# A change to a kernel

A Trainium2 kernel in Tile. Each change is traced through the code before it is run; then its result is given, and at the end why.

## The inputs

From the reference program:

~~~python
D_MODEL = 1024
BATCH = 1
SEQ = 128
DEPTH = 1
DEC_BATCH = 1
DEC_SEQ = 512
PAST_LEN = 128
GRID_W = 64
N_HEADS = 8
HEAD_DIM = 64
V_DIM = 2 * HEAD_DIM
D_ATTN = N_HEADS * 2 * HEAD_DIM
N_POOL_GROUPS = 4
POOL_WINDOWS = (2, 4, 8, 16)
D_POOL = D_MODEL // 2
POOL_GROUP_DIM = D_POOL // N_POOL_GROUPS
D_FF = 2816
CONV_W = 3
ROPE_BASE = 10000.0
Q_BLOCK = 128
EPS = 1e-6
D_IN = D_POOL + 3 * D_ATTN + 2 * D_MODEL
kernel_name = "hybrid_pool_diffattn_prefix_dit_step"
_drawn_inputs = setup_inputs
def setup_inputs(seed: int = 0) -> dict:
    key = jax.random.key(seed)
    ks = jax.random.split(key, 26)
    nrm = jax.random.normal
    f32 = jnp.float32
    return {
        "x_prompt": nrm(ks[0], (BATCH, SEQ, D_MODEL), f32),
        "x_sample": nrm(ks[1], (DEC_BATCH, DEC_SEQ, D_MODEL), f32),
        "cache_k": nrm(ks[2], (DEC_BATCH, DEPTH, PAST_LEN, N_HEADS, 2, HEAD_DIM), f32),
        "cache_v": nrm(ks[3], (DEC_BATCH, DEPTH, PAST_LEN, N_HEADS, V_DIM), f32),
        "c": nrm(ks[4], (DEC_BATCH, D_MODEL), f32),
        "c_ctx": nrm(ks[5], (D_MODEL,), f32),
        "w_ada": nrm(ks[6], (DEPTH, D_MODEL, 6 * D_MODEL), f32) * D_MODEL ** -0.5,
        "b_ada": nrm(ks[7], (DEPTH, 6 * D_MODEL), f32) * 0.01,
        "w_in": nrm(ks[8], (DEPTH, D_MODEL, D_IN), f32) * D_MODEL ** -0.5,
        "w_pool": nrm(ks[9], (DEPTH, N_POOL_GROUPS, POOL_GROUP_DIM, POOL_GROUP_DIM), f32) * POOL_GROUP_DIM ** -0.5,
        "pool_scale": 1.0 + 0.1 * nrm(ks[10], (DEPTH, D_POOL), f32),
        "w_proj_a": nrm(ks[11], (DEPTH, D_POOL, D_MODEL), f32) * D_POOL ** -0.5,
        "w_proj_b": nrm(ks[12], (DEPTH, D_ATTN, D_MODEL), f32) * D_ATTN ** -0.5,
        "w_out": nrm(ks[13], (DEPTH, D_MODEL, D_MODEL), f32) * D_MODEL ** -0.5,
        "lam_q1": nrm(ks[14], (DEPTH, HEAD_DIM), f32) * 0.1,
        "lam_k1": nrm(ks[15], (DEPTH, HEAD_DIM), f32) * 0.1,
        "lam_q2": nrm(ks[16], (DEPTH, HEAD_DIM), f32) * 0.1,
        "lam_k2": nrm(ks[17], (DEPTH, HEAD_DIM), f32) * 0.1,
        "subln_w": 1.0 + 0.1 * nrm(ks[18], (DEPTH, V_DIM), f32),
        "norm1_w": 1.0 + 0.1 * nrm(ks[19], (DEPTH, D_MODEL), f32),
        "norm2_w": 1.0 + 0.1 * nrm(ks[20], (DEPTH, D_MODEL), f32),
        "w_ffn_in": nrm(ks[21], (DEPTH, D_MODEL, 2 * D_FF), f32) * D_MODEL ** -0.5,
        "ffn_conv_w": nrm(ks[22], (DEPTH, CONV_W, D_FF), f32) * CONV_W ** -0.5,
        "ffn_conv_b": nrm(ks[23], (DEPTH, D_FF), f32) * 0.01,
        "w_ffn_out": nrm(ks[24], (DEPTH, D_FF, D_MODEL), f32) * D_FF ** -0.5,
        "final_norm_w": 1.0 + 0.1 * nrm(ks[25], (D_MODEL,), f32),
    }
def setup_inputs(seed=0):
    import zlib
    import numpy as np
    out = dict(_drawn_inputs(seed))
    spreads = {}
    factors = {'b_ada': 3.771,
     'lam_q1': 200.0,
     'ffn_conv_b': 8.0,
     'cache_k': 3.519,
     'cache_v': 3.011,
     'lam_q2': 5.131}
    for name, (base, spread) in spreads.items():
        noise = np.random.default_rng([zlib.crc32(name.encode()), seed]).standard_normal(out[name].shape)
        drawn = base * np.exp(spread * noise) if base else spread * noise
        out[name] = __import__('jax').numpy.asarray(drawn.astype(out[name].dtype))
    for name, factor in factors.items():
        out[name] = (out[name] * factor).astype(out[name].dtype)
    return out
~~~

## The kernel

This version passes the check below. Parts that the changes do not touch are left out, as marked.

~~~python
import math
from contextlib import ExitStack
import numpy as np
import concourse.bass as bass
import concourse.tile as tile
from concourse import mybir
from concourse._compat import with_exitstack
from concourse.masks import make_identity
F32 = mybir.dt.float32
F32R = mybir.dt.float32r
AF = mybir.ActivationFunctionType
ALU = mybir.AluOpType
AX = mybir.AxisListType
PSUM = bass.MemoryType.PSUM
P = 128
D = 1024
KD = D // P
LAT = 512
PRO = 128
TOK = LAT + PRO
HALF = TOK // 2
NT = TOK // P
NH = 8
HD = 64
NG = 4
FF = 2816
NF = FF // P
GRID_W = 64
EPS = 1e-6
LAM_INIT = 0.8 - 0.6 * math.exp(-0.3 * 0)
COL_U, COL_Q, COL_K, COL_V, COL_G = 0, 512, 1536, 2560, 3584
V_C, V_CC, V_N1, V_N2, V_PS, V_CW, V_CB, V_SUB, V_END = 0, 8, 16, 24, 32, 36, 102, 124, 125
def shape_constants():
    inv = 10000.0 ** (-np.arange(16, dtype=np.float32) / np.float32(16))
    inv = inv.astype(np.float32)
    t = np.arange(LAT)
    pos = np.stack([(t // GRID_W), (t % GRID_W)]).astype(np.float32)
    cos = np.ones((P, LAT), np.float32)
    sin = np.zeros((P, LAT), np.float32)
    for p in range(P):
        axis, half, fr = (p % 64) // 32, (p % 32) // 16, p % 16
        ang = pos[axis] * inv[fr]
        cos[p] = np.cos(ang)
        sin[p] = np.sin(ang) * (1.0 if half else -1.0)
    rc = np.ones((1, NG, 2, 8), np.float32)
    for g in range(NG):
        h = 2 ** g
        rc[0, g, 0, :h] = 1.0 / (np.arange(h) + h)
        rc[0, g, 1, :h - 1] = 1.0 / (2 * h - 1 - np.arange(h - 1))
    sel5 = np.zeros((5, 2), np.float32)
    sel5[[0, 1, 4], 0] = 1.0
    sel5[[2, 3, 4], 1] = 1.0
    pick = np.zeros((40, NH, P), np.float32)
    pick[np.arange(NH), np.arange(NH), :] = 1.0
    pick[32 + np.arange(NH), np.arange(NH), :] = 1.0
    return {"k_cos": cos, "k_sin": sin, "k_rc": rc.reshape(1, NG * 16), "k_sel5": sel5,
            "k_pick": pick.reshape(40, NH * P)}
@with_exitstack
def trunk_kernel(ctx: ExitStack, tc: tile.TileContext, a: dict, o: list):
# ... lines 60 to 72 left out
    def x_rows(t):
        return x_s[t * P:(t + 1) * P, :] if t < 4 else x_p
    def y_rows(t):
        return y_sample[t * P:(t + 1) * P, :] if t < 4 else y_prompt
    const = ctx.enter_context(tc.tile_pool(name="const", bufs=1))
    wpool = ctx.enter_context(tc.tile_pool(name="wpool", bufs=4))
    res = ctx.enter_context(tc.tile_pool(name="res", bufs=1))
    psS = ctx.enter_context(tc.tile_pool(name="psS", bufs=2, space=PSUM))
    psP = ctx.enter_context(tc.tile_pool(name="psP", bufs=1, space=PSUM))
    psB = ctx.enter_context(tc.tile_pool(name="psB", bufs=2, space=PSUM))
    turn = [0]
    def bankS(name):
        return psS.tile([P, 2, 512], F32, tag="S", name=name)
    def bankP(name):
        return psP.tile([P, 2, 512], F32, tag="P", name=name)
    def bank2(name):
        turn[0] += 1
        return bankP(name) if turn[0] % 3 == 0 else bankS(name)
    def bank1(name):
        return psB.tile([P, 512], F32, tag="B", name=name)
    def f(ap):
        return ap.bitcast(F32)
    def two(ap):
        return ap.rearrange("p (b n) -> p b n", b=2)
    def wload(src, shape, name, eng=nc.vector):
        n = shape[0] * shape[1]
        raw = wpool.tile([P, 1024], F32, tag="raw", name=f"raw_{name}", bufs=3)
        rv = raw[:, :n]
        nc.sync.dma_start(rv.rearrange("p (a b) -> p a b", a=shape[0]), src)
        hi = wpool.tile([P, 1024], F32R, tag="whi", name=f"whi_{name}")
        lo = wpool.tile([P, 1024], F32R, tag="wlo", name=f"wlo_{name}")
        nc.scalar.copy(hi[:, :n], rv)
        eng.tensor_tensor(lo[:, :n], rv, f(hi[:, :n]), ALU.subtract)
        return (hi[:, :n].rearrange("p (a b) -> p a b", a=shape[0]),
                lo[:, :n].rearrange("p (a b) -> p a b", a=shape[0]))
    def wcols(w, c0, ncol, k0, nk, name, eng=nc.vector):
        src = w[k0 * P:(k0 + nk) * P, c0:c0 + ncol].rearrange("(k p) n -> p k n", p=P)
        return wload(src, (nk, ncol), name, eng)
    pinned = [False]
    def pin(ins):
        if pinned[0]:
            tc.keep_in_program_order(ins)
    def mm(out, s, m, start, stop):
        pin(nc.tensor.matmul(out, s, m, start=start, stop=stop))
    def tr(out, x):
        pin(nc.tensor.transpose(out, x, ident))
    def mm3(out, sh, sl, mh, ml, start, stop):
        mm(out, sh, mh, start, False)
        mm(out, sh, ml, False, False)
        mm(out, sl, mh, False, stop)
    def proj(ps, w, act, nk, c0=0, halves=(0, 1)):
        (wh, wl), (ah, al) = w, act
        for k in range(nk):
            for i, (s, m) in enumerate(((wh, ah), (wh, al), (wl, ah))):
                for b in halves:
                    mm(ps[:, b, :HALF], s[:, k, c0:c0 + P], m[:, k, b * HALF:(b + 1) * HALF],
                       k == 0 and i == 0, k == nk - 1 and i == 2)
    def proj_steps(ps, w, act):
        (wh, wl), (ah, al) = w, act
        for k in range(KD):
            for i, (x, m) in enumerate(((wh, ah), (wh, al), (wl, ah))):
                for b in range(2):
                    mm(ps[:, b, :HALF], x[:, k, :], m[:, k, b * HALF:(b + 1) * HALF],
                       k == 0 and i == 0, k == KD - 1 and i == 2)
            if k < KD - 1:
                yield
    ident = const.tile([P, P], F32, tag="ident", name="ident")
    make_identity(nc, ident)
    eps = const.tile([P, 1], F32, tag="eps", name="eps")
    nc.vector.memset(eps, EPS)
    one = const.tile([P, 1], F32, tag="one", name="one")
    nc.vector.memset(one, 1.0)
    onerow = const.tile([P, 15], F32R, tag="onerow", name="onerow")
    nc.vector.tensor_scalar(onerow, ident[:, 0:1].to_broadcast([P, 15]), 0.0, None, ALU.mult)
    nc.vector.tensor_copy(onerow[:, 7:8], one)
    ones = const.tile([P, P], F32R, tag="ones", name="ones")
    nc.vector.tensor_copy(ones, one.to_broadcast([P, P]))
    sel5 = const.tile([5, 2], F32, tag="sel5", name="sel5")
    vcol = const.tile([P, V_END], F32, tag="vcol", name="vcol")
    sc = const.tile([P, 2, KD], F32, tag="silu", name="silu")
    cst = const.tile([P, KD, 4], F32R, tag="cst", name="cst")
    rcp = const.tile([P, NG, 2, 8], F32, tag="rcp", name="rcp")
    neglam = const.tile([P, 1], F32, tag="neglam", name="neglam")
    sub8 = const.tile([P, 1], F32, tag="sub8", name="sub8")
    modc = {n: const.tile([P, KD, 2], F32, tag=n, name=n) for n in ("sc1", "sh1", "sc2", "sh2")}
    hT = [res.tile([P, KD, TOK], F32R, tag=f"r{i}", name=f"hT{i}") for i in range(2)]
    def put_shift(dst, ps, js):
        pin(nc.vector.tensor_copy(dst[:, js, :], ps))
    def put_scale(dst, v0, ps, js):
        w = vcol[:, v0 + js.start:v0 + js.stop].unsqueeze(2).to_broadcast([P, js.stop - js.start, 2])
        pin(nc.vector.scalar_tensor_tensor(dst[:, js, :], ps, 1.0, w, ALU.add, ALU.mult))
    def put(which, ps, js):
        if which in ("sh1", "sh2"):
            put_shift(modc[which], ps, js)
        else:
            put_scale(modc[which], V_N1 if which == "sc1" else V_N2, ps, js)
    def ada_acc(pool, col, hf, name):
        c0 = col + hf * 512
        acc = pool.tile([P, 2, 512], F32, tag="acc", name=f"acc_{name}{hf}", bufs=2)
        nc.gpsimd.memset(acc, 0.0)
        for c in range(2):
            nc.sync.dma_start(acc[0:1, c, :], b_ada[:, c0:c0 + 512])
        for u in range(4):
            raw = wpool.tile([P, 2, 512], F32, tag="raw", name=f"raw_{name}{hf}{u}", bufs=3)
# ... lines 177 to 182 left out
    def acc_split(acc, name):
        hi = wpool.tile([P, 2, 512], F32R, tag="whi", name=f"bh_{name}")
        lo = wpool.tile([P, 2, 512], F32R, tag="wlo", name=f"bl_{name}")
        nc.scalar.copy(hi, acc)
        nc.vector.tensor_tensor(lo, acc, f(hi), ALU.subtract)
        return hi, lo
    def acc_rows(acc, i, ps):
        for n, x in enumerate(acc_split(acc, f"n2{i}")):
            for c in range(2):
                r = 2 * i + c
                mm(ps[:8, :], onerow[:, 7 - r:15 - r], x[:, c, :], i + n + c == 0, i + n + c == 5)
    def rows_cols(pool, ps):
        rows = pool.tile([8, 512], F32, tag="n2rows", name="n2rows", bufs=1)
        nc.vector.tensor_copy(rows, ps[:8, :])
        yield
        yield
        pc = bank1("pc_n2")
        for j in range(4):
            pin(nc.tensor.transpose(pc[:, j * 8:(j + 1) * 8], rows[:, j * P:(j + 1) * P], ident[:8, :8]))
        cols = pc[:, :32].rearrange("p (j w h c) -> p w h j c", w=2, h=2, c=2)
        for w, which in enumerate(("sh2", "sc2")):
            for hf in range(2):
                put(which, cols[:, w, hf], slice(hf * 4, hf * 4 + 4))
    def acc_bcast(acc, dst, cols, name):
        hi, lo = acc_split(acc, name)
        for c in range(2):
            pb = bank1(f"pb_{name}{c}")
            mm(pb, ones, hi[:, c, :], True, False)
            mm(pb, ones, lo[:, c, :], False, True)
            nc.scalar.copy(dst[c][:, cols], pb)
            if c == 0:
                yield
    def rstd_of(pool, ss, name, n=1):
        r = pool.tile([P, n], F32, tag="rstd", name=f"rstd_{name}", bufs=4)
        nc.scalar.activation(r, ss, AF.Sqrt, bias=eps, scale=1.0 / D)
        nc.vector.reciprocal(r, r)
        return r
    with tc.tile_pool(name="boot", bufs=1, reuse_waits="tile") as boot:
        chunks = [(which, col, q) for q in range(4) for which, col in (("sh1", 0), ("sc1", D))]
        XT_ACT = (0, 1, 2, 3)
        H_POOL = (7,)
        BOOT = ("n0 i0 n1 x0 i1 n2 x1 y0 i2 n3 x2 n4 i3 a00 y1 i4 y2 x3 a01 y3 d10 x4 d11 l10 r0 s0 l11 c0 a10 z0 u0 "
                "y4 v d20 a11 r1 l20 c1 d21 u1 a20 h0 l21 d30 m0 a21 h1 t0 l30 k0 r2 s2 q0 m1 d31 z2 a30 t1 d40 c2 "
                "l31 k1 d41 l40 q1 a31 l41 d50 w0 r3 l50 c3 d51 w1 u2 u3 l51 h2 a50 a40 h3 m2 a51 t2 d60 a41 m3 r5 "
                "d61 l60 k2 c5 r4 l61 s1 q2 c4 d70 z1 u5 t3 w2 d71 u4 l70 k3 h4 a60 l71 a70 h5 m4 a61 t4 a71 m5 r6 "
                "c6 k4 r7 c7 u6 t5 q3 u7 h6 w3 k5 h7 m6 q4 t6 w4 m7 k6 t7 q5 w5 q6 w6 k7 q7 w7 ")
        pinned[0] = True
        vc_ = boot.tile([16, P], F32, tag="vc", name="vc")
        vr = boot.tile([V_END - 16, P], F32, tag="vr", name="vr")
# ... lines 232 to 234 left out
        for t in range(NT):
            xn.append(boot.tile([P, D], F32, tag="xn", name=f"xn{t}", bufs=NT))
            nc.sync.dma_start(xn[t], x_rows(t))
        for ap, r0 in ((a["norm1_w"], V_N1), (a["norm2_w"], V_N2), (a["pool_scale"], V_PS),
                       (a["ffn_conv_b"], V_CB), (a["subln_w"], V_SUB)):
            n = ap.shape[-1] // P
            pin(nc.gpsimd.dma_start(vr[r0 - 16:r0 - 16 + n, :], ap.rearrange("o (r p) -> (o r) p", p=P)))
        pin(nc.gpsimd.dma_start(vr[V_CW - 16:V_CW - 16 + 3 * NF, :],
                                a["ffn_conv_w"].rearrange("o j (r p) -> (o j r) p", p=P)))
        pin(nc.gpsimd.dma_start(sel5, a["k_sel5"]))
        araw, arow = {}, {}
        def ada_load(which, col, q):
            c0 = col + q * 256
            for u in range(2):
                r = boot.tile([P, 4, 256], F32, tag="araw", name=f"araw_{which}{q}{u}", bufs=16)
                nc.sync.dma_start(r, w_ada[4 * u * P:(4 * u + 4) * P, c0:c0 + 256].rearrange("(k p) n -> p k n", p=P))
                araw[which, q, u] = r
        def w_load(i):
            raw = wraw[i] = wpool.tile([P, 1024], F32, tag="raw", name=f"raw_first{i}", bufs=3)
            if i == 2:
                nc.sync.dma_start(raw.rearrange("p (k n) -> p k n", n=P),
                                  w_in[:, COL_Q + P:COL_Q + 2 * P].rearrange("(k p) n -> p k n", p=P))
                return
            to = raw.rearrange("p (k j n) -> p k j n", j=2, n=P)
            for j, col in enumerate((COL_Q, COL_K)):
                nc.sync.dma_start(to[:, :, j, :],
                                  w_in[4 * i * P:4 * (i + 1) * P, col:col + P].rearrange("(k p) n -> p k n", p=P))
        for which, col, q in chunks:
            arow[which, q] = boot.tile([5, 256], F32, tag="rows", name=f"rows_{which}{q}", bufs=8)
            pin(nc.gpsimd.dma_start(arow[which, q][4:5, :], b_ada[:, col + q * 256:col + q * 256 + 256]))
        wraw = {}
        for n, ch in enumerate(chunks):
# ... lines 267 to 269 left out
        warm = boot.tile([P, 2], F32, tag="warm", name="warm")
# ... lines 271 to 276 left out
        cck = boot.tile([P, KD, 4], F32, tag="cck", name="cck")
        nc.vector.memset(cck, 0.0)
        nc.vector.tensor_copy(cck.rearrange("p k (c z) -> p z k c", z=2)[:, 0, :, :], sc.rearrange("p c k -> p k c"))
        for c in range(2):
            nc.vector.tensor_copy(cst[:, :, 2 * c], sc[:, c, :])
            nc.vector.tensor_tensor(cst[:, :, 2 * c + 1], sc[:, c, :], f(cst[:, :, 2 * c]), ALU.subtract)
        xT = res.tile([P, KD, TOK], F32, tag="r2", name="xT")
        SS, TURN, SPLIT, SUM, STEP, FIRST = {}, {}, {}, {}, {}, {}
        def x_square(t):
            junk = boot.tile([P, D], F32, tag="junk", name=f"junk{t}")
            SS[t] = boot.tile([P, 1], F32, tag="ss", name=f"ss{t}", bufs=NT)
            pin(nc.scalar.activation(junk, xn[t], AF.Square, accum_out=SS[t]))
            pin(nc.scalar.activation(SS[t], SS[t], AF.Sqrt, bias=eps, scale=1.0 / D))
        def x_norm(t):
            pin(nc.vector.reciprocal(SS[t], SS[t]))
            pin(nc.vector.tensor_scalar(xn[t], xn[t], SS[t], None, ALU.mult))
        def x_turn(t):
            TURN[t] = bankS(f"pt{t}")
            for j in range(KD):
                tr(TURN[t][:, j // 4, (j % 4) * P:(j % 4 + 1) * P], xn[t][:, j * P:(j + 1) * P])
        def x_out(t):
            dst, src = xT[:, :, t * P:(t + 1) * P], TURN[t].rearrange("p b (j n) -> p (b j) n", j=4)
            pin(nc.scalar.copy(dst, src) if t in XT_ACT else nc.vector.tensor_copy(dst, src))
        def vectors():
            pv2 = bankP("pv2")[:, 0, :]
            pin(nc.tensor.transpose(pv2[:, :V_END - 16], vr, ident[:V_END - 16, :V_END - 16]))
            pin(nc.vector.tensor_copy(vcol[:, 16:], pv2[:, :V_END - 16]))
            pin(nc.vector.tensor_scalar(sub8, vcol[:, V_SUB:V_SUB + 1], 1.0 - LAM_INIT, None, ALU.mult))
        def ada_hi(i):
            i, u = divmod(i, 10)
            which, _, q = chunks[i]
            if q:
                SPLIT[i, u] = [boot.tile([P, 4, 256], F32R, tag=t, name=f"{t}_{which}{q}{u}", bufs=n)
                               for t, n in (("xn", NT), ("araw", 16))]
            else:
                SPLIT[i, u] = [wpool.tile([P, 4, 256], F32R, tag=t, name=f"{t}_{which}{q}{u}") for t in ("whi", "wlo")]
            pin(nc.scalar.copy(SPLIT[i, u][0], araw[which, q, u]))
        def ada_lo(i):
            i, u = divmod(i, 10)
            which, _, q = chunks[i]
            pin(nc.vector.tensor_tensor(SPLIT[i, u][1], araw[which, q, u], f(SPLIT[i, u][0]), ALU.subtract))
        def ada_sum(i):
            i, u = divmod(i, 10)
            which, _, q = chunks[i]
            if u == 0:
                SUM[i] = bank1(f"ps_{which}{q}")
            w = [(cst, x) for x in SPLIT[i, u]] if i else [(cck, araw[which, q, u])]
            todo = [(cs[:, 4 * u + k, :], x[:, k, :]) for cs, x in w for k in range(4)]
            for n, (s_, m_) in enumerate(todo):
                mm(SUM[i][:4, :256], s_, m_, u + n == 0, u == 1 and n == len(todo) - 1)
        def ada_rows(i):
            which, _, q = chunks[i]
            pin(nc.scalar.copy(arow[which, q][:4, :], SUM[i][:4, :256]))
        def ada_cols(i):
            which, _, q = chunks[i]
            for j in range(2):
                mm(SUM[i][:, 256 + 2 * j:258 + 2 * j], arow[which, q][:, j * P:(j + 1) * P], sel5, True, True)
        def ada_put(i):
            which, _, q = chunks[i]
            put(which, SUM[i][:, 256:260].rearrange("p (j c) -> p j c", c=2), slice(q * 2, q * 2 + 2))
        SEG = (0, slice(0, LAT)), (1, slice(LAT, TOK))
        def h_hi(k):
            for c, sl in SEG:
                pin(nc.scalar.activation(hT[0][:, k, sl], xT[:, k, sl], AF.Identity,
                                         bias=modc["sh1"][:, k, c:c + 1], scale=modc["sc1"][:, k, c:c + 1]))
        def h_all(k):
            for c, sl in SEG:
                pin(nc.vector.tensor_scalar(xT[:, k, sl], xT[:, k, sl], modc["sc1"][:, k, c:c + 1],
                                            modc["sh1"][:, k, c:c + 1], ALU.mult, ALU.add))
        def h_lo(k):
            pin((nc.gpsimd if k in H_POOL else nc.vector).tensor_tensor(hT[1][:, k, :], xT[:, k, :], f(hT[0][:, k, :]),
                                                                        ALU.subtract))
        def w_hi(i):
            FIRST[i] = [wpool.tile([P, KD, P], F32R, tag=t, name=f"{t}_first{i}") for t in ("whi", "wlo")]
            pin(nc.scalar.copy(FIRST[i][0].rearrange("p k n -> p (k n)"), wraw[i]))
        def w_lo(i):
            hi, lo = (x.rearrange("p k n -> p (k n)") for x in FIRST[i])
            pin(nc.gpsimd.tensor_tensor(lo, wraw[i], f(hi), ALU.subtract))
        def part(j, k):
            if k == 0:
                P0[j] = (bankS, bankP, bankS)[j](("psq0", "psk0", "psq1")[j])
            ws, n0 = (FIRST[k // 4], 2 * (k % 4) + j) if j < 2 else (FIRST[2], k)
            for n, (w, x) in enumerate(((0, 0), (0, 1), (1, 0))):
                for b in range(2):
                    mm(P0[j][:, b, :HALF], ws[w][:, n0, :], hT[x][:, k, b * HALF:(b + 1) * HALF],
                       k + n == 0, k == KD - 1 and n == 2)
        P0 = {}
        ops = {"n": x_square, "i": x_norm, "x": x_turn, "y": x_out, "v": vectors, "d": ada_hi, "l": ada_lo, "a": ada_sum,
               "r": ada_rows, "c": ada_cols, "u": ada_put, "h": h_hi, "m": h_all, "t": h_lo, "s": w_hi, "z": w_lo,
               "q": lambda k: part(0, k), "k": lambda k: part(1, k), "w": lambda k: part(2, k)}
        pinned[0] = True
        for op in BOOT.split():
            ops[op[0]](*map(int, op[1:].split()))
        pinned[0] = False
    oraw = res.tile([P, NH, TOK], F32, tag="r2", name="oraw")
    hctx = ExitStack()
    hp_ = hctx.enter_context(tc.tile_pool(name="hp", bufs=1, reuse_waits="tile", side="right"))
    PADW = 8 + LAT + 16 + PRO + 8
    U = {}
    onecol = hp_.tile([P, 79], F32R, tag="onecol", name="onecol")
    nc.vector.tensor_scalar(onecol, ident[:, 0:1].to_broadcast([P, 79]), 0.0, None, ALU.mult)
    nc.vector.tensor_copy(onecol[:, 39:40], one)
    ssq = hp_.tile([40, HALF], F32, tag="ssq", name="ssq")
    SHUF = [i ^ 16 for i in range(32)]
    KEYS = P + TOK
    PBUFS = 7
    MIX = "u0 8g n0 1g n1 2g m0 4g n2 u1 1g n3 1g m1 2g n4 1g n5 1g u2 1g m2 2g n6 1g n7 u3 1g m3 14g"
    PHASES = (
# ... lines 385 to 394 left out
    def gate_load(j, i):
        return wcols(w_in, COL_G + i * D + j * P, P, 0, KD, f"g{i}{j}")
    def gate_proj(j, i):
        ps = bank2(f"ps_g{i}{j}")
        proj(ps, gate_load(j, i), hT, KD)
        G[j, i] = ps
    def gate_sig(j, i):
        s = tmp.tile([P, TOK], F32, tag="t1", name=f"sg{i}{j}")
        nc.scalar.activation(two(s), G[j, i][:, :, :HALF], AF.Sigmoid)
        return s
    def gates():
        for j in range(2):
            for i in range(2):
                ps = bank2(f"ps_g{i}{j}")
                yield from proj_steps(ps, gate_load(j, i), hT)
                G[j, i] = ps
                sig[j, i] = gate_sig(j, i)
                yield
    gate = gates()
    def gate_steps(n):
        for _ in range(n):
            next(gate, None)
    with tc.tile_pool(name="att", bufs=2, reuse_waits="tile") as att:
        cos = hp_.tile([P, LAT], F32, tag="u2", name="cos")
        sin = hp_.tile([P, LAT], F32, tag="u3", name="sin")
        CK, CV = {}, {}
        def cache_load(kind, i):
            src, dst, n = {"ck": (cache_k, CK, 2), "cv": (cache_v, CV, 1)}[kind]
            dst[i] = att.tile([P, 256], F32, tag=kind, name=f"{kind}{i}", bufs=n)
            nc.sync.dma_start(dst[i], src[:, i * 256:(i + 1) * 256])
        def load_attention():
            nc.sync.dma_start(cos, a["k_cos"])
            nc.sync.dma_start(sin, a["k_sin"])
            cache_load("ck", 0)
            cache_load("cv", 0)
            lamv = att.tile([P, 4, HD], F32, tag="rsh", name="lamv")
            pin(nc.gpsimd.dma_start(rcp.rearrange("p g e n -> p (g e n)"), a["k_rc"].broadcast_to([P, NG * 16])))
            for i, n in enumerate(("lam_q1", "lam_k1", "lam_q2", "lam_k2")):
                pin(nc.gpsimd.dma_start(lamv[:, i, :], a[n].broadcast_to([P, HD])))
            lprod = att.tile([P, 2, HD], F32, tag="ry", name="lprod")
            lsum = att.tile([P, 2], F32, tag="z", name="lsum", bufs=4)
            for i in range(2):
                nc.vector.tensor_tensor(lprod[:, i, :], lamv[:, 2 * i, :], lamv[:, 2 * i + 1, :], ALU.mult)
            nc.vector.tensor_reduce(lsum, lprod, AX.X, ALU.add)
            nc.scalar.activation(lsum, lsum, AF.Exp)
            nc.vector.tensor_tensor(neglam, lsum[:, 1:2], lsum[:, 0:1], ALU.subtract)
            nc.vector.tensor_scalar(neglam, neglam, LAM_INIT, None, ALU.subtract)
        def rope(ps, name, scale):
            sh = att.tile([P, TOK], F32, tag="rsh", name=f"rsh_{name}")[:, :LAT]
            y_ = att.tile([P, TOK], F32, tag="ry", name=f"ry_{name}")
            nc.scalar.activation(two(y_), ps[:, :, :HALF], AF.Copy, scale=scale)
            y = y_[:, :LAT]
            nc.vector.stream_shuffle(sh, y, SHUF)
            nc.gpsimd.tensor_tensor(y, y, cos, ALU.mult)
            nc.vector.tensor_tensor(sh, sh, sin, ALU.mult)
            nc.vector.tensor_tensor(y, y, sh, ALU.add)
            return y_
        def q_load(h):
            return wcols(w_in, COL_Q + h * P, P, 0, KD, f"q{h}", nc.gpsimd)
        def k_load(h):
            return wcols(w_in, COL_K + h * P, P, 0, KD, f"k{h}", nc.gpsimd)
        def q_part(h, ps=None, bank=bankP):
            if ps is None:
                w = weights("q", h)
                ps = bank(f"psq{h}")
                yield from proj_steps(ps, w, hT)
            y = rope(ps, f"q{h}", 0.125)
            qd = [att.tile([P, TOK], F32R, tag=f"qd{m}", name=f"qd{m}_{h}") for m in range(2)]
            ql = att.tile([P, TOK], F32R, tag="ql", name=f"ql{h}")
            for r, o, t in MAPS(qd):
                nc.scalar.copy(t[r], y[r])
                nc.vector.tensor_tensor(ql[r], y[r], f(t[r]), ALU.subtract)
                nc.gpsimd.tensor_copy(t[o], f(t[r]))
            Q[h] = qd, ql
        def MAPS(pair):
            lo, hi = slice(0, HD), slice(HD, P)
            return (lo, hi, pair[0]), (hi, lo, pair[1])
        def k_tiles(h):
            K[h] = [hp_.tile([P, KEYS], F32R, tag=f"ks{m}", name=f"ks{m}_{h}", bufs=2) for m in range(2)]
        def k_split(h, y, cols):
            for r, o, t in MAPS(K[h]):
                nc.scalar.copy(t[r, cols], y[r])
                nc.vector.tensor_tensor(t[o, cols], y[r], f(t[r, cols]), ALU.subtract)
        def between(h, bank=bankS):
            ps = bank(f"mx{h}")
            if 0 <= h < NH:
                tr(ps[:, 0, :P], Y[h][:, LAT:TOK])
            if h + 1 < NH:
                tr(ps[:, 0, P:2 * P], CK[(h + 1) // 2][:, (h + 1) % 2 * P:((h + 1) % 2 + 1) * P])
            for b in range(2):
                for i, x in enumerate(SQ.get(h - 2, ())):
                    c = 32 * b + h - 2
                    mm(ps[:40, 1, :HALF], onecol[:, 39 - c:79 - c], x[:, b * HALF:(b + 1) * HALF],
                       b + i == 0, b + i == 2)
            if 0 <= h < NH:
                nk = att.tile([P, P], F32, tag="nk", name=f"nk{h}", bufs=1)
                nc.scalar.copy(nk, ps[:, 0, :P])
                nc.gpsimd.dma_start(nck[:, h * P:(h + 1) * P], nk)
            if h + 1 < NH:
                k_split(h + 1, ps[:, 0, P:2 * P], slice(0, P))
            if h == 2:
                nc.vector.tensor_copy(ssq, ps[:40, 1, :HALF])
            elif h > 2:
                nc.vector.tensor_tensor(ssq, ssq, ps[:40, 1, :HALF], ALU.add)
        def k_part(h, ps=None):
            if ps is None:
                w = weights("k", h)
                ps = bankP(f"psk{h}")
                yield from proj_steps(ps, w, hT)
            y = rope(ps, f"k{h}", 1.0)
            k_split(h, y, slice(P, KEYS))
            Y[h] = y
        def v_load(hp):
            return [wcols(w_in, COL_V + hp * 256, 256, 4 * i, 4, f"v{hp}{i}") for i in range(2)]
        def v_part(hp):
            w = weights("v", hp)
            c0 = hp * 256
            vp = [[att.tile([P, n, 256], F32R, tag=f"v{i}{j}", name=f"v{i}{j}_{hp}", bufs=1)
                   for j, n in enumerate((1, 2, 2, 1))] for i in range(2)]
            V[hp] = [[x[0][:, 0, :], x[1][:, 0, :], x[1][:, 1, :], x[2][:, 0, :], x[2][:, 1, :], x[3][:, 0, :]]
                     for x in vp]
            nc.scalar.copy(vp[0][0][:, 0, :], CV[hp])
            nc.vector.tensor_tensor(vp[1][0][:, 0, :], CV[hp], f(vp[0][0][:, 0, :]), ALU.subtract)
            for j, ts in enumerate(((0, 1), (2, 3), (4,))):
                pair = bank1(f"psv{hp}{j}").rearrange("p (t n) -> p t n", t=2)
                for t in ts:
                    for k in range(KD):
                        wh, wl = w[k // 4]
                        hh = hT[0][:, k, t * P:(t + 1) * P]
                        hl = hT[1][:, k, t * P:(t + 1) * P]
                        mm3(pair[:, t % 2, :], hh, hl, wh[:, k % 4, :], wl[:, k % 4, :], k == 0, k == KD - 1)
                        if k % 2 and (t, k) != (ts[-1], KD - 1):
                            yield
                ps, vh, vl = pair[:, :len(ts), :], vp[0][j + 1], vp[1][j + 1]
                if j == 2:
                    nv = att.tile([P, 256], F32, tag="nk", name=f"nv{hp}", bufs=1)
                    nc.scalar.copy(nv, ps[:, 0, :])
                    nc.gpsimd.dma_start(ncv[:, c0:c0 + 256], nv)
                nc.scalar.copy(vh, ps)
                nc.vector.tensor_tensor(vl, ps, f(vh), ALU.subtract)
                if j < 2:
                    yield True
        def scores(out, h, m, q0, k0, n):
            qd, ql = Q[h]
            r, _, k = MAPS(K[h])[m]
            mm(out, qd[m][:, q0:q0 + P], k[:, k0:k0 + n], True, False)
            mm(out, ql[r, q0:q0 + P], k[r, k0:k0 + n], False, True)
        def attend(h, t, m):
            name = f"{h}{t}"
            if m == 0:
                Z[h, t] = [att.tile([P, 2], F32, tag=x, name=f"{x}_{name}", bufs=4) for x in ("z", "nm")]
            z, nm = Z[h, t]
            ps = bankS(f"s{name}{m}")
            if t < 4:
                for b in range(2):
                    scores(ps[:, b, :HALF], h, m, t * P, b * HALF, HALF)
                maps = ((m, ps[:, :, :HALF], KEYS - P, 2 if m else PBUFS),)
            else:
                for i in range(2):
                    scores(ps[:, i, :P], h, i, LAT, KEYS - P, P)
                maps = [(i, ps[:, i:i + 1, :P], P, 1) for i in range(2)]
            for i, s, n, bufs in maps:
                nc.vector.tensor_reduce(nm[:, i:i + 1], s, AX.XY, ALU.max, negate=True)
                p = att.tile([P, n], F32, tag=f"p{i}{n}", name=f"p{i}_{name}", bufs=bufs)
                nc.scalar.activation(p.rearrange("p (b n) -> p b n", b=s.shape[1]), s, AF.Exp,
                                     bias=nm[:, i:i + 1], accum_out=z[:, i:i + 1])
                if i == 0:
                    A[h, t] = p
                    continue
                nc.vector.reciprocal(z, z)
                nc.vector.tensor_tensor(z[:, 1:2], z[:, 1:2], neglam, ALU.mult)
                nc.scalar.activation(p, p, AF.Copy, scale=z[:, 1:2])
                nc.vector.scalar_tensor_tensor(A[h, t], A[h, t], z[:, 0:1], p, ALU.mult, ALU.add)
        def turned(h, i):
            k0 = 2 * i
            pt = bankS(f"pat{h}{k0}")
            for i in range(2):
                if k0 + i < 5:
                    for t in range(4):
                        tr(pt[:, i, t * P:(t + 1) * P], A[h, t][:, (k0 + i) * P:(k0 + i + 1) * P])
            if k0 == 4:
                tr(pt[:, 1, :P], A[h, 4])
            th = att.tile([P, 2, 512], F32R, tag="th", name=f"th{h}{k0}")
            tl = att.tile([P, 2, 512], F32R, tag="tl", name=f"tl{h}{k0}")
            if k0 < 4:
                nc.scalar.copy(th, pt)
                nc.vector.tensor_tensor(tl, pt, f(th), ALU.subtract)
            else:
                fl = "p b n -> p (b n)"
                nc.scalar.copy(th.rearrange(fl)[:, :TOK], pt.rearrange(fl)[:, :TOK])
                nc.vector.tensor_tensor(tl.rearrange(fl)[:, :TOK], pt.rearrange(fl)[:, :TOK],
                                        f(th.rearrange(fl)[:, :TOK]), ALU.subtract)
            TT[h, k0] = pt, th, tl
        def values(h, i):
            vh, vl = V[h // 2]
            vc = slice((h % 2) * P, (h % 2 + 1) * P)
            if i == 0:
                PO[h] = bank1(f"po{h}")
            po, k0 = PO[h], 2 * i
            pt, th, tl = TT[h, k0]
            for i in range(2):
                kt = k0 + i
                if kt < 5:
                    mm3(po, vh[kt][:, vc], vl[kt][:, vc], th[:, i, :], tl[:, i, :], kt == 0, kt == 4)
            if k0 < 4:
                return
            pp = pt[:, 1, 256:384]
            mm3(pp, vh[5][:, vc], vl[5][:, vc], th[:, 1, :P], tl[:, 1, :P], True, True)
            nc.scalar.copy(oraw[:, h, :LAT], po)
            nc.scalar.copy(oraw[:, h, LAT:], pp)
            sq = att.tile([P, TOK], F32, tag="rsh", name=f"sq{h}")
            nc.gpsimd.tensor_tensor(sq, oraw[:, h, :], oraw[:, h, :], ALU.mult)
            sh = att.tile([P, TOK], F32R, tag="th", name=f"sqh{h}")
            sl = att.tile([P, TOK], F32R, tag="tl", name=f"sql{h}")
            nc.scalar.copy(sh, sq)
            nc.vector.tensor_tensor(sl, sq, f(sh), ALU.subtract)
            SQ[h] = sh, sl
        def u_load(g):
            return wcols(w_in, COL_U + g * P, P, 0, KD, f"u{g}")
        def u_part(g):
            w = weights("u", g)
            ps = bankP(f"psu{g}")
            yield from proj_steps(ps, w, hT)
            u = hp_.tile([P, PADW], F32, tag=("ks0", "ks1", "u2", "u3")[g], name=f"u{g}", bufs=2 if g < 2 else 1)
            nc.gpsimd.memset(u, 0.0)
            nc.scalar.copy(u[:, 8:8 + HALF], ps[:, 0, :HALF])
            nc.scalar.copy(u[:, 8 + HALF:8 + LAT], ps[:, 1, :LAT - HALF])
            nc.scalar.copy(u[:, 24 + LAT:24 + LAT + PRO], ps[:, 1, LAT - HALF:HALF])
            U[g] = u
        def u_pool(g):
            u = U[g]
            eng = nc.vector if g < 2 else nc.gpsimd
            s, n, step = u, PADW, 1
            for i in range(g + 1):
                s2 = att.tile([P, PADW], F32, tag="rsh", name=f"s{g}{i}")
                eng.tensor_tensor(s2[:, :n - step], s[:, :n - step], s[:, step:n], ALU.add)
                s, n, step = s2, n - step, step * 2
            hw = 2 ** g
            e2 = att.tile([P, 2, 2, 8], F32, tag="edge", name=f"edge{g}")
            seqs = ((0, LAT, 8), (1, PRO, 24 + LAT))
            edges = [(q, e, m, base + i0) for q, n, base in seqs
                     for e, m, i0 in ((0, hw, 0), (1, hw - 1, n - hw + 1)) if m]
            for q, e, m, c in edges:
                eng.tensor_tensor(e2[:, q, e, :m], s[:, c - hw:c - hw + m], rcp[:, g, e, :m], ALU.mult)
                eng.tensor_tensor(e2[:, q, e, :m], e2[:, q, e, :m], u[:, c:c + m], ALU.subtract)
            for q, n, base in seqs:
                nc.vector.scalar_tensor_tensor(u[:, base:base + n], s[:, base - hw:base - hw + n], 0.5 / hw,
                                               u[:, base:base + n], ALU.mult, ALU.subtract)
            for q, e, m, c in edges:
                eng.tensor_copy(u[:, c:c + m], e2[:, q, e, :m])
        Q, K, V, Y, Z, A, TT, PO, SQ = {}, {}, {}, {}, {}, {}, {}, {}, {}
        need = [("q", 1), ("k", 1), ("v", 0)]
        for h in range(1, NH - 1):
            need += [("q", h + 1), ("k", h + 1)] + ([("v", h // 2)] if h % 2 == 0 else [])
        need += [("u", g) for g in range(NG)]
        loads = {"q": q_load, "k": k_load, "v": v_load, "u": u_load}
        W = {}
        def weights(kind, i):
            n = need.index((kind, i))
            for st in need[n:n + 2]:
                if st not in W:
                    W[st] = loads[st[0]](st[1])
            return W[kind, i]
        def each(gen):
            for _ in gen:
                pass
        queue = {"p": [], "b": []}
        def project(b, n):
            while n:
                gen = queue[b][0]
                if next(gen, gen) is gen:
                    queue[b].pop(0)
                n -= 1
        def step(h, op):
            kind, i = op[0], int(op[1:] or 0) if op[0] in "STPm" else 0
            if op[-1] == "g":
                gate_steps(int(op[:-1]))
            elif op[-1] in queue:
                project(op[-1], int(op[:-1] or 1))
            elif kind == "S":
                attend(h, i // 10, i % 10)
            elif kind == "T":
                turned(h - 1, i)
            elif kind == "P":
                values(h - 1, i)
            elif kind == "m":
                u_pool(i)
            else:
                between(NH + 1 if kind == "z" else h)
        W["q", 1] = FIRST[2]
        weights("q", 1)
        pinned[0] = True
        load_attention()
        pinned[0] = False
        k_tiles(0)
        between(-1, lambda name: bank1(name).rearrange("p (o n) -> p o n", o=1))
        each(q_part(0, P0[0]))
        each(k_part(0, P0[1]))
        each(q_part(1, P0[2]))
        pinned[0] = True
        def line_up(h):
            if h == NH - 1:
                queue["p"] += [u_part(g) for g in range(NG)]
                return
            k_tiles(h + 1)
            if h < NH - 2:
                cache_load("cv" if h % 2 else "ck", h // 2 + 1)
            if h % 2 == 0:
                queue["p"].append(k_part(h + 1))
                queue["b"].append(v_part(h // 2))
            else:
                queue["p"] += [q_part(h + 1), k_part(h + 1)] + ([q_part(h + 2)] if h + 2 < NH else [])
        for h, ops in enumerate(PHASES):
            if h < NH:
                line_up(h)
            for op in ops.split():
                step(h, op)
        pinned[0] = False
    with ExitStack() as mctx:
        mrg = mctx.enter_context(tc.tile_pool(name="mrg", bufs=1, reuse_waits="tile"))
        on = [mrg.tile([P, NH, TOK], F32R, tag=f"on{i}", name=f"on{i}") for i in range(2)]
        mix = [mrg.tile([P, NG, TOK], F32R, tag=f"mix{i}", name=f"mix{i}") for i in range(2)]
        tmp = mctx.enter_context(tc.tile_pool(name="mtmp", bufs=4, reuse_waits="tile"))
        with tc.tile_pool(name="pmix", bufs=1, reuse_waits="tile") as pmx:
            praw = wpool.tile([P, 1024], F32, tag="raw", name="pick_raw", bufs=3)
            nc.sync.dma_start(praw[:40, :], a["k_pick"])
            pick_ = wpool.tile([P, 1024], F32R, tag="whi", name="pick")
            nc.scalar.copy(pick_[:40, :], praw[:40, :])
            pick = pick_[:40, :].rearrange("p (h j) -> p h j", h=NH)
            rh = pmx.tile([40, HALF], F32R, tag="rh", name="rh")
            rl = pmx.tile([40, HALF], F32R, tag="rl", name="rl")
            def head_scales():
                rr = ssq
                nc.scalar.activation(rr, ssq, AF.Sqrt, bias=eps[:40], scale=1.0 / P)
                nc.vector.reciprocal(rr, rr)
                nc.scalar.copy(rh, rr)
                nc.vector.tensor_tensor(rl, rr, f(rh), ALU.subtract)
            def head_norm(h):
                y = pmx.tile([P, TOK], F32, tag="t0", name=f"on32_{h}", bufs=2)
                for b in range(2):
                    bs = slice(b * HALF, (b + 1) * HALF)
                    pr = bank1(f"pr{h}{b}")
                    for i, s in enumerate((rh, rl)):
                        mm(pr[:, :HALF], pick[32 * b:32 * b + NH, h, :], s[32 * b:32 * b + NH, :], i == 0, i == 1)
                    nc.vector.scalar_tensor_tensor(y[:, bs], oraw[:, h, bs], sub8, pr[:, :HALF],
                                                   ALU.mult, ALU.mult)
                nc.scalar.copy(on[0][:, h, :], y)
                (nc.gpsimd if h % 2 else nc.vector).tensor_tensor(on[1][:, h, :], y, f(on[0][:, h, :]), ALU.subtract)
            def u_split(g):
                ph = pmx.tile([P, 1, TOK], F32R, tag="t5", name=f"ph{g}", bufs=1)
                pl = pmx.tile([P, 1, TOK], F32R, tag="t6", name=f"plo{g}", bufs=1)
                for o0, n, base in ((0, LAT, 8), (LAT, PRO, 24 + LAT)):
                    uv = U[g][:, base:base + n]
                    nc.scalar.copy(ph[:, 0, o0:o0 + n], uv)
                    nc.gpsimd.tensor_tensor(pl[:, 0, o0:o0 + n], uv, f(ph[:, 0, o0:o0 + n]), ALU.subtract)
                U[g] = ph, pl
            def u_mix(g):
                (wh, wl), (ah, al) = wp, U[g]
                ps_ = vcol[:, V_PS + g:V_PS + g + 1]
                for b in range(2):
                    bs = slice(b * HALF, (b + 1) * HALF)
                    pm = bank1(f"pm{g}{b}")[:, :HALF]
                    mm3(pm, wh[:, g, :], wl[:, g, :], ah[:, 0, bs], al[:, 0, bs], True, True)
                    nc.scalar.activation(mix[0][:, g, bs], pm, AF.Copy, scale=ps_)
                    nc.vector.scalar_tensor_tensor(mix[1][:, g, bs], pm, ps_, f(mix[0][:, g, bs]),
                                                   ALU.mult, ALU.subtract)
            wp = wload(w_pool.rearrange("g c e -> c g e"), (NG, P), "wp")
            head_scales()
            pinned[0] = True
            for op in MIX.split():
                if op[-1] == "g":
# ... lines 766 to 770 left out
                else:
                    head_norm(int(op[1]))
            pinned[0] = False
        hctx.close()
        res2 = ctx.enter_context(tc.tile_pool(name="res2", bufs=1, reuse_waits="tile", side="right"))
        actx = ExitStack()
        accp = actx.enter_context(tc.tile_pool(name="accp", bufs=2, reuse_waits="tile", side="right"))
        mg = [(res, res2)[i].tile([P, KD, TOK], F32R, tag=f"r{2 + i}", name=f"mg{i}") for i in range(2)]
# ... lines 779 to 795 left out
        wpa = None
        pinned[0] = True
        for j in range(KD):
            def more(n):
                for _ in range(n if j else 0):
                    next(later, None)
# ... lines 802 to 818 left out
            nc.scalar.copy(mg[0][:, j, :], ga)
            nc.vector.tensor_tensor(mg[1][:, j, :], ga, f(mg[0][:, j, :]), ALU.subtract)
            if j + 2 < KD:
                sig[j + 2, 0], sig[j + 2, 1] = gate_sig(j + 2, 0), gate_sig(j + 2, 1)
                more(2)
    h2 = mg
    tail = ctx.enter_context(tc.tile_pool(name="tail", bufs=1, reuse_waits="tile"))
    x2 = [tail.tile([P, D], F32, tag=f"x2_{t}", name=f"x2_{t}") for t in range(NT)]
    g2 = [tail.tile([P, D], F32, tag=f"g2_{c}", name=f"g2_{c}") for c in range(2)]
    def ffn_half(i, u):
        w = wcols(w_fi, u * FF + i * P, P, 0, KD, f"f{'au'[u]}{i}")
        ps = bank2(f"pf{'au'[u]}{i}")
        proj(ps, w, h2, KD, halves=(0,))
        return ps, w
    def ffn_proj(i, u):
        if (i, u) in early or i < 2:
            ps, w = early.get((i, u)) or ffn_half(i, u)
            proj(ps, w, h2, KD, halves=(1,))
            return ps
        w = wcols(w_fi, u * FF + i * P, P, 0, KD, f"f{'au'[u]}{i}")
        ps = bank2(f"pf{'au'[u]}{i}")
        proj(ps, w, h2, KD)
        return ps
    early = {}
    with tc.tile_pool(name="wo", bufs=1, reuse_waits="tile") as wo:
        for t in range(NT):
            nc.sync.dma_start(x2[t], x_rows(t))
        woA = [res.tile([P, 5, D], F32R, tag=f"r{i}", name=f"woA{i}") for i in range(2)]
        woB = [wo.tile([P, 3, D], F32R, tag=f"woB{i}", name=f"woB{i}") for i in range(2)]
        def wo_of(i, k):
            return woA[i][:, k, :] if k < 5 else woB[i][:, k - 5, :]
        for k in range(KD):
            raw = wpool.tile([P, 1024], F32, tag="raw", name=f"raw_wo{k}", bufs=3)
            nc.sync.dma_start(raw, w_out[k * P:(k + 1) * P, :])
            nc.scalar.copy(wo_of(0, k), raw)
            nc.vector.tensor_tensor(wo_of(1, k), raw, f(wo_of(0, k)), ALU.subtract)
        Y2 = {}
        def out_steps(t):
            ts = slice(t * P, (t + 1) * P)
            ps = bank2(f"pso{t}")
            for k in range(KD):
                for i, (s, m) in enumerate(((0, 0), (0, 1), (1, 0))):
                    for b in range(2):
                        mm(ps[:, b, :], mg[s][:, k, ts], wo_of(m, k)[:, b * 512:(b + 1) * 512],
                           k == 0 and i == 0, k == KD - 1 and i == 2)
                if k % 2 and k < KD - 1:
                    yield
            y = Y2[t] = wo.tile([P, D], F32, tag="y", name=f"y{t}", bufs=2)
# ... lines 867 to 869 left out
            ss = wo.tile([P, 1], F32, tag="ss", name=f"ss2_{t}", bufs=4)
# ... lines 871 to 873 left out
        def modulate(t):
            c, ts, y = t // 4, slice(t * P, (t + 1) * P), Y2[t]
            h32 = wo.tile([P, KD, P], F32, tag="h32", name=f"h32_{t}", bufs=1)
# ... lines 877 to 888 left out
            for k in range(0, KD, n):
                ks = slice(k, k + n)
                nc.scalar.copy(h2[0][:, ks, ts], h32[:, ks, :])
                nc.vector.tensor_tensor(h2[1][:, ks, ts], h32[:, ks, :], f(h2[0][:, ks, ts]), ALU.subtract)
        pinned[0] = True
        first = [out_steps(t) for t in range(2)]
        for n in (2, 9):
# ... lines 896 to 902 left out
        for n, (i, u) in enumerate(((0, 0), (0, 1), (1, 0))):
            if n == 2:
                modulate(NT - 1)
            early[i, u] = ffn_half(i, u)
        pinned[0] = False
    actx.close()
    ffn = ctx.enter_context(tc.tile_pool(name="ffn", bufs=2, reuse_waits="tile"))
    fw = ffn.tile([P, D], F32, tag="fw", name="fw", bufs=1)
    nc.gpsimd.dma_start(fw, a["final_norm_w"].unsqueeze(0).broadcast_to([P, D]))
    GRP = 11
    def gate2():
        for hf in range(2):
            for acc in ada_acc(ffn, 5 * D, hf, "g2"):
                yield
            yield from acc_bcast(acc, g2, slice(hf * 512, hf * 512 + 512), f"g2{hf}")
        yield
    def ffn_tile(i, gh, gl):
        pa, pu = (ffn_proj(i, u) for u in range(2))
        av = ffn.tile([P, TOK], F32, tag="av", name=f"av{i}", bufs=1)
        cv = ffn.tile([P, TOK], F32, tag="cv", name=f"cv{i}")
# ... lines 923 to 932 left out
        nc.scalar.copy(gh, cv)
        nc.vector.tensor_tensor(gl, cv, f(gh), ALU.subtract)
    sqs = ffn.tile([P, NT, 4], F32, tag="sqs", name="sqs", bufs=1)
    def finish(t, pieces):
        zs, c0 = [], 512
        for n, ps in enumerate(pieces):
            cs = slice(c0, c0 + ps.shape[-1])
            c0 = cs.stop
            y = ffn.tile([P, 512], F32, tag="yr", name=f"yr11{t}{n}")[:, :ps.shape[-1]]
# ... lines 942 to 950 left out
        r = ffn.tile([P, 1], F32, tag="rstd", name=f"rstd_n3_{t}", bufs=4)
# ... lines 952 to 959 left out
    for g in range(NF // GRP):
        gA = [res.tile([P, 8, TOK], F32R, tag=f"r{i}", name=f"gA{g}{i}") for i in range(2)]
        gB = [ffn.tile([P, GRP - 8, TOK], F32R, tag=f"gB{i}", name=f"gB{g}{i}", bufs=1) for i in range(2)]
        def g_of(i, j):
            return gA[i][:, j, :] if j < 8 else gB[i][:, j - 8, :]
# ... lines 965 to 967 left out
        for hf in range(2):
            last = g == 1 and hf == 1
            pair = [bank2(f"acc{g}{hf}{i}") for i in range(2)]
            acc = [pair[t // 2][:, t % 2, :] for t in range(4)] + ([] if last else [bank1(f"acc{g}{hf}4")])
            acc = [[x] for x in acc]
            if last:
# ... lines 974 to 977 left out
                units = [(0, 1)] + [(u, 2) for u in range(1, GRP, 2)]
            blocks = [[u] for u in units]
            if last:
                blocks = blocks[:-3] + [units[-3:]]
            hs = slice(hf * 512, hf * 512 + 512)
            for blk in blocks:
                w = {}
                for u, n in blk:
                    wh, wl = wcols(w_fo, hf * 512, 512, g * GRP + u, n, f"fo{g}{hf}{u}")
                    for j in range(n):
                        w[u + j] = wh[:, j, :], wl[:, j, :]
                for t in range(NT):
                    ts = slice(t * P, (t + 1) * P)
                    for b, ps in enumerate(acc[t]):
                        n = ps.shape[-1]
                        for j, (wh, wl) in w.items():
                            mm3(ps, g_of(0, j)[:, ts], g_of(1, j)[:, ts], wh[:, b * n:(b + 1) * n],
                                wl[:, b * n:(b + 1) * n], j == 0, j == GRP - 1)
            for t in range(NT):
                if last:
                    finish(t, acc[t])
                    continue
                y = ffn.tile([P, 512], F32, tag="yr", name=f"yr{g}{hf}{t}")
                nc.vector.tensor_tensor(y, acc[t][0], g2[t // 4][:, hs], ALU.mult)
                nc.vector.tensor_tensor(x2[t][:, hs], x2[t][:, hs], y, ALU.add)
                if g == 1:
                    y = ffn.tile([P, 512], F32, tag="yr", name=f"sq3_{t}")
                    nc.scalar.activation(y, x2[t][:, hs], AF.Square, accum_out=sqs[:, t, 0:1])
                    nc.gpsimd.tensor_tensor(x2[t][:, hs], x2[t][:, hs], fw[:, hs], ALU.mult)
_INS = ["x_prompt", "x_sample", "cache_k", "cache_v", "c", "c_ctx", "w_ada", "b_ada", "w_in", "w_pool",
        "pool_scale", "w_proj_a", "w_proj_b", "w_out", "lam_q1", "lam_k1", "lam_q2", "lam_k2", "subln_w",
        "norm1_w", "norm2_w", "w_ffn_in", "ffn_conv_w", "ffn_conv_b", "w_ffn_out", "final_norm_w"]
_OUTS = [(1, PRO, D), (1, LAT, D), (1, 1, PRO, NH, 2, HD), (1, 1, PRO, NH, P)]
def kernel(**inputs):
    import concourse.bacc as _bacc
    from concourse.bass_utils import run_bass_kernel_spmd as _run
    nc = _bacc.Bacc("TRN2", target_bir_lowering=False, num_devices=1)
    arrays, args = {}, {}
    host = {n: np.ascontiguousarray(inputs[n]) for n in _INS}
    host.update(shape_constants())
    for n, v in host.items():
        arrays[f"in_{n}_dram"] = v
        args[n] = nc.dram_tensor(f"in_{n}_dram", v.shape, mybir.dt.from_np(v.dtype), kind="ExternalInput").ap()
    outs = [nc.dram_tensor(f"out_{i}_dram", s, F32, kind="ExternalOutput").ap() for i, s in enumerate(_OUTS)]
    with tile.TileContext(nc, schedule_with_timeline_sim=True) as tc:
        trunk_kernel(tc, args, outs)
    r = _run(nc, [arrays], core_ids=[0])
    return tuple(r.results[0][f"out_{i}_dram"] for i in range(len(_OUTS)))
~~~

## The check

Each version is built for the chip and then run in the instruction-level simulator with its race detector on. The run must end, and the outputs must be finite and agree with the reference within bounds. A version can fail by a data race, a semaphore race, a deadlock, NaN or inf, wrong values, a read of memory that it has not written, or a refusal by the build. The simulator fills memory that was never written with NaN and refuses most reads of bytes that still belong to an earlier tile. Tile gives a tile its slot at its first write; tiles of one tag take their slots in the order in which the code first writes them, while other ready work may be reordered; a deadlock over slots is found when the kernel is built.

## Change 1, to the kernel above

~~~diff
--- before.py
+++ after.py
@@ -460,10 +460,10 @@
                 yield from proj_steps(ps, w, hT)
             y = rope(ps, f"q{h}", 0.125)
             qd = [att.tile([P, TOK], F32R, tag=f"qd{m}", name=f"qd{m}_{h}") for m in range(2)]
-            ql = att.tile([P, TOK], F32R, tag="ql", name=f"ql{h}")
-            for r, o, t in MAPS(qd):
+            ql = QL[h % 2]
+            for (r, o, t), (_, _, l) in zip(MAPS(qd), MAPS(ql)):
                 nc.scalar.copy(t[r], y[r])
-                nc.vector.tensor_tensor(ql[r], y[r], f(t[r]), ALU.subtract)
+                nc.vector.tensor_tensor(l[r], y[r], f(t[r]), ALU.subtract)
                 nc.gpsimd.tensor_copy(t[o], f(t[r]))
             Q[h] = qd, ql
         def MAPS(pair):
@@ -536,9 +536,9 @@
                     yield True
         def scores(out, h, m, q0, k0, n):
             qd, ql = Q[h]
-            r, _, k = MAPS(K[h])[m]
+            k = K[h][m]
             mm(out, qd[m][:, q0:q0 + P], k[:, k0:k0 + n], True, False)
-            mm(out, ql[r, q0:q0 + P], k[r, k0:k0 + n], False, True)
+            mm(out, ql[m][:, q0:q0 + P], k[:, k0:k0 + n], False, True)
         def attend(h, t, m):
             name = f"{h}{t}"
             if m == 0:
@@ -681,6 +681,10 @@
                 u_pool(i)
             else:
                 between(NH + 1 if kind == "z" else h)
+        QL = [[att.tile([P, TOK], F32R, tag=f"ql{i}{m}", name=f"ql{i}{m}", bufs=1) for m in range(2)] for i in range(2)]
+        for pair in QL:
+            for _, o, t in MAPS(pair):
+                nc.gpsimd.memset(f(t[o]), 0.0)
         W["q", 1] = FIRST[2]
         weights("q", 1)
         pinned[0] = True
~~~

### Trace

1. The diff, in order.
   - `q_part`: the rotating `ql` (tag "ql", two slots by pool default) becomes `QL[h % 2]`, a pair of tiles. The low part goes to `l[r]`.
   - `scores`: the second matmul reads all 128 partitions of `ql[m]` and `K[h][m]` instead of the 64-row slice `r`.
   - Before `W["q", 1]`: four tiles `ql00, ql01, ql10, ql11`, each [128, 640] F32R, bufs=1, in pool `att`. GpSimd memsets the `o` rows of each to zero.

2. Is the zipped loop aimed at the right rows? `MAPS(ql)` gives (0:64, 64:128, ql[0]) and (64:128, 0:64, ql[1]). For m=0, `l[r]` is ql[0] rows 0:64; for m=1 it is ql[1] rows 64:128. The inputs `y[r]` and `t[r]` start on the same partition as the output, so the Vector operands share a start quadrant. The memset covers ql[0] rows 64:128 and ql[1] rows 0:64. Between them every row is written once, and no later write touches the zero half.

3. Is the arithmetic kept? `k_split` puts the high part of k in `t[r]` and the low part in `t[o]`. The first matmul gives qhi·(khi + klo). The new second matmul gives qlo·khi over rows `r` plus 0·klo over rows `o`. The `o` rows of K are written finite values for columns 0:128 by `between` and for 128:768 by `k_part`, so no NaN is multiplied by zero. The product equals the old one. K=128, M=128, N=320 or 128 in F32R is the shape class of the first matmul. Both matmuls now use the whole row span and the same output columns: start=True, then start=False, as before.

4. Are names and first writes in place? `QL` is built before `each(q_part(0, P0[0]))`, the first body run that looks it up. The `f(t[o])` view is a F32 bitcast, and GpSimd writes SBUF only. The zero bits are valid in F32R. The memsets precede every matmul read in the code, so Tile has the dependency. The new lines have no first-read gap.

5. Does sharing QL[h % 2] between heads h and h+2 overwrite live data? Previously head h+2 took a rotating slot and waited for release of head h's tile. A fixed tile follows code order only. For odd h, `line_up` queues `q_part(h + 2)` in phase h: q(h+1), k(h+1), q(h+2), eight `next` calls each, so the third part ends on the 24th "p" call, provided the queue was empty. If an `S` of head h is coded after that call, it would read head h+2's low part. Head 3 into QL[1] during phase 1 is the first such case. Head 2 into QL[0] comes after phase 0. PHASES is left out, so the order of the 24th call and the last `S` is not shown. This stays open and the verdict cannot rest on it.

6. Does `att` still have room? Two tiles of 640·4 = 2560 bytes (5120) become four (10240): +5120 bytes per partition. The growth is larger than a small margin, so the total is formed in bytes per partition at the attention stage, with small tiles padded to 32.
   - const: ident 512, eps 32, one 32, onerow 64, ones 512, sel5 32, vcol 512, silu 64, cst 128, rcp 256, neglam 32, sub8 32, four modc 256. Sum 2464.
   - wpool: raw 3·4096, whi 4·4096, wlo 4·4096. Sum 45056.
   - res: r0, r1, r2 at 8·640·4 = 20480 each. Sum 61440.
   - hp: onecol 320, ssq 1280, u2 and u3 at PADW 672·4 = 2688 each, ks0 and ks1 at 2·3072 each. Sum 320 + 1280 + 5376 + 12288 = 19264.

7. The `att` pool with the change:
   - ck 2048, cv 1024: 3072.
   - rsh 2·2688 (the `u_pool` tiles are the widest): 5376; running 8448.
   - ry 2·2560: 5120; 13568.
   - z and nm, four each at 32: 256; 13824.
   - qd0, qd1, two each: 10240; 24064.
   - ql00 to ql11: 10240; 34304.
   - nk 1024; 35328.
   - v tiles, 2·(1+2+2+1)·1024: 12288; 47616.
   - p0640 at PBUFS 7: 17920; 65536. p1640, two: 5120; 70656.
   - p0128 and p1128: 1024; 71680.
   - th and tl, 2·4096 each: 16384; 88064.
   - edge 2·128: 256; 88320.

8. Totals: 2464 + 45056 + 61440 + 19264 + 88320 = 216544. The Trainium skill's SBUF page gives 224 KiB active less 16 KiB of DMA descriptor scratch, about 208 KiB usable, which is 212992 bytes. The new kernel is 3552 over. With the old `ql` the sum is 211424, which fits with 1568 to spare, in agreement with the passing version.

9. Could anything in the sum be absent at that point? `boot` has closed before `hp` and `att` open. `hp` lies on the right side, but it is open for the whole of `att`, and U and ssq live on into the merge stage. const, wpool and res are open throughout. Pool slots are per tag, so "p0640" cannot lend a slot to "ql00". The old "ql" tag has no user left and is not counted. Even dropping every padding estimate recovers only a few hundred bytes. Unprinted lines could only add tiles. The overrun stands.

10. Weighing: the arithmetic, partitions and zero halves hold. The possible overwrite of QL[1] depends on unseen phase strings and would show only in a run. The space overrun is certain on every schedule and is met first, while the pools are laid out in the build. The forecast is a refusal by the build for lack of SBUF space.

Verdict before the run: the build refuses it (chance of passing: 6 in 100).

### Result

The version was refused by the build.

~~~text
ValueError: Not enough space for pool "att" with 86.25 kb per partition, max_allocated=0 in MemoryType.SB. There was 82.625 kb per partition left
  Pool allocated at kernel.py:417
  line 1027, in kernel: trunk_kernel(tc, args, outs)
~~~

## Trying a fix

Steps 6 to 8 found it: pool "att" asks 86.25 kb, step 7's 88320 bytes, against 82.625 kb, or 84608, left. It is 3712 short, not 3552. Contained `p1` lifetimes and later `ck` loads give 4096 back. Step 5's open overwrite is closed by rotating `ql` slots.

~~~diff
--- before.py
+++ after.py
@@ -420,5 +420,5 @@
         CK, CV = {}, {}
         def cache_load(kind, i):
-            src, dst, n = {"ck": (cache_k, CK, 2), "cv": (cache_v, CV, 1)}[kind]
+            src, dst, n = {"ck": (cache_k, CK, 1), "cv": (cache_v, CV, 1)}[kind]
             dst[i] = att.tile([P, 256], F32, tag=kind, name=f"{kind}{i}", bufs=n)
             nc.sync.dma_start(dst[i], src[:, i * 256:(i + 1) * 256])
@@ -461,6 +461,7 @@
             y = rope(ps, f"q{h}", 0.125)
             qd = [att.tile([P, TOK], F32R, tag=f"qd{m}", name=f"qd{m}_{h}") for m in range(2)]
-            ql = QL[h % 2]
+            ql = [att.tile([P, TOK], F32R, tag=f"ql{m}", name=f"ql{m}_{h}") for m in range(2)]
             for (r, o, t), (_, _, l) in zip(MAPS(qd), MAPS(ql)):
+                nc.gpsimd.memset(f(l[o]), 0.0)
                 nc.scalar.copy(t[r], y[r])
                 nc.vector.tensor_tensor(l[r], y[r], f(t[r]), ALU.subtract)
@@ -549,5 +550,5 @@
                 for b in range(2):
                     scores(ps[:, b, :HALF], h, m, t * P, b * HALF, HALF)
-                maps = ((m, ps[:, :, :HALF], KEYS - P, 2 if m else PBUFS),)
+                maps = ((m, ps[:, :, :HALF], KEYS - P, 1 if m else PBUFS),)
             else:
                 for i in range(2):
@@ -556,5 +557,5 @@
             for i, s, n, bufs in maps:
                 nc.vector.tensor_reduce(nm[:, i:i + 1], s, AX.XY, ALU.max, negate=True)
-                p = att.tile([P, n], F32, tag=f"p{i}{n}", name=f"p{i}_{name}", bufs=bufs)
+                p = att.tile([P, n], F32, tag="p1" if i else f"p0{n}", name=f"p{i}_{name}", bufs=bufs)
                 nc.scalar.activation(p.rearrange("p (b n) -> p b n", b=s.shape[1]), s, AF.Exp,
                                      bias=nm[:, i:i + 1], accum_out=z[:, i:i + 1])
@@ -682,8 +683,4 @@
             else:
                 between(NH + 1 if kind == "z" else h)
-        QL = [[att.tile([P, TOK], F32R, tag=f"ql{i}{m}", name=f"ql{i}{m}", bufs=1) for m in range(2)] for i in range(2)]
-        for pair in QL:
-            for _, o, t in MAPS(pair):
-                nc.gpsimd.memset(f(t[o]), 0.0)
         W["q", 1] = FIRST[2]
         weights("q", 1)
@@ -702,6 +699,7 @@
                 return
             k_tiles(h + 1)
-            if h < NH - 2:
-                cache_load("cv" if h % 2 else "ck", h // 2 + 1)
+            if h < NH - 2 and h % 2:
+                for kind in ("ck", "cv"):
+                    cache_load(kind, h // 2 + 1)
             if h % 2 == 0:
                 queue["p"].append(k_part(h + 1))
~~~

One `p1` slot replaces two of 2560 and one of 512, and `ck` drops 1024: 88320 becomes 84224, 384 below the 84608 left. Each `p1` tile ends before the next begins in code; `ck` is last read in `between` before its reload. The four `ql` slots keep the original rotation, with memsets repeated per head. Remaining risk is scheduling around left-out PHASES, since single slots add waits, and a pool size miscounted by more than 384. Chance of passing: 84 in 100.

The patched version passed the check.

The run confirms that the lighter pool builds and computes right values in the simulator; the patched version was not run on a chip. It cures the shortage. It gives up the second `p1` buffer, the earlier `ck` loads and the one-time zero fill. No run tested a hunk alone. With rotating tiles each head reads its own low part in any phase order; whether there was an overwrite to prevent rests on the left-out PHASES. `PBUFS` is another place to save, with its own scheduling risk.

## Why change 1 failed

A pool must fit in what the open pools leave, as the message shows. The Trainium skill's SBUF page sets the whole: 224 KiB active less 16 KiB of DMA descriptor scratch. Before the change, `ql` had one tag of two slots, 5120 bytes, so "att" needed 83200 bytes and fitted with 1408 to spare beside `const`, `wpool`, `res` and `hp_`.

On a chip. The build refuses this version, so no program exists and nothing reaches a chip.

The trace in hindsight. The forecast was right, by the right cause. Steps 6 to 8 decided it.

Step 8's "1568 to spare" is 1408. The trace leaves 212992 − 128224 = 84768 bytes for "att", 160 more than the message does. The printed lines do not explain those 160 bytes.

Step 2's "every row is written once" is false: the `l[r]` halves are rewritten by each head of one parity, four heads per pair.

Step 5 rested on the left-out PHASES and stays undecided. The patched version replaces QL by rotating tiles, so its pass does not show whether head h+2 would have overwritten live data.

To carry over. When a change adds tiles, tags or slots in a nearly full SBUF, add up in bytes every pool open at that point and compare the sum with what the DMA descriptor scratch leaves.
